# A change to a kernel

A Trainium2 kernel in Tile for eight cores. Each change is traced through the code before it is run; then its result is given, and at the end why.

## The inputs

From the reference program:

~~~python
D_MODEL = 1024
BATCH = 1
SEQ = 512
DEPTH = 1
D_MIX = D_MODEL
D_A = D_MIX // 2
A_GROUPS = 4
A_DH = D_A // A_GROUPS
A_CHUNK = 128
D_B = D_MIX - D_A
B_HEADS = 8
B_DH = D_B // B_HEADS
B_BLOCK = 256
B_TOPK = 3
B_QCHUNK = 64
D_IN_PROJ = 2 * D_A + 3 * D_B
D_PLE = 256
N_GROUPS = 4
EXP_PER_GROUP = 8
N_EXPERTS = N_GROUPS * EXP_PER_GROUP
D_FF_EXP = 256
TOP_K_EXP = 2
MOE_TCHUNK = 2048
EPS = 1e-6
NEG = -1e30
kernel_name = "hymba_gmlp_moba_hiermoe_block"
_drawn_inputs = setup_float32
def setup_float32(seed: int = 0) -> dict:
    key = jax.random.key(0)
    ks = jax.random.split(key, 24)
    f = jnp.float32
    nrm = lambda k, shape, s: jax.random.normal(k, shape, f) * s
    gain = lambda k, shape: 1.0 + 0.05 * jax.random.normal(k, shape, f)
    L = DEPTH
    return {
        "x": jax.random.normal(ks[0], (BATCH, SEQ, D_MODEL), f),
        "p": jax.random.normal(ks[1], (DEPTH, BATCH, SEQ, D_PLE), f),
        "g_mix": gain(ks[2], (L, D_MODEL)),
        "w_in": nrm(ks[3], (L, D_MODEL, D_IN_PROJ), D_MODEL ** -0.5),
        "g_v_a": gain(ks[4], (L, D_A)),
        "w_s": nrm(ks[5], (L, A_GROUPS, A_CHUNK, A_CHUNK), A_CHUNK ** -0.5),
        "b_s": 1.0 + 0.1 * jax.random.normal(ks[6], (L, A_GROUPS, A_CHUNK), f),
        "g_q": gain(ks[7], (L, B_DH)),
        "g_k": gain(ks[8], (L, B_DH)),
        "g_out_a": gain(ks[9], (L, D_A)),
        "g_out_b": gain(ks[10], (L, D_B)),
        "w_out": nrm(ks[11], (L, D_MIX, D_MODEL), D_MIX ** -0.5),
        "g_ffn": gain(ks[12], (L, D_MODEL)),
        "w_group": nrm(ks[13], (L, D_MODEL, N_GROUPS), D_MODEL ** -0.5),
        "w_expert": nrm(ks[14], (L, D_MODEL, N_EXPERTS), D_MODEL ** -0.5),
        "w_gate_e": nrm(ks[15], (L, N_EXPERTS, D_MODEL, D_FF_EXP), D_MODEL ** -0.5),
        "w_up_e": nrm(ks[16], (L, N_EXPERTS, D_MODEL, D_FF_EXP), D_MODEL ** -0.5),
        "w_down_e": nrm(ks[17], (L, N_EXPERTS, D_FF_EXP, D_MODEL), D_FF_EXP ** -0.5),
        "g_ple": gain(ks[18], (L, D_MODEL)),
        "w_ple": nrm(ks[19], (L, D_PLE, D_MODEL), D_PLE ** -0.5),
        "w_ple_gate": nrm(ks[20], (L, D_MODEL, D_MODEL), D_MODEL ** -0.5),
    }
def setup_float32(seed=0):
    import zlib
    import numpy as np
    out = dict(_drawn_inputs(seed))
    spreads = {}
    factors = {'g_ple': 8.0}
    for name, (base, spread) in spreads.items():
        noise = np.random.default_rng([zlib.crc32(name.encode()), seed]).standard_normal(out[name].shape)
        drawn = base * np.exp(spread * noise) if base else spread * noise
        out[name] = __import__('jax').numpy.asarray(drawn.astype(out[name].dtype))
    for name, factor in factors.items():
        out[name] = (out[name] * factor).astype(out[name].dtype)
    return out
def setup_inputs():
    return {k: jnp.asarray(v).astype(jnp.bfloat16) for k, v in setup_float32(0).items()}
~~~

## The kernel

This version passes the check below.

~~~python
import concourse.bass as bass
from concourse import mybir
from concourse.masks import make_identity
BF = mybir.dt.bfloat16
F32 = mybir.dt.float32
U32 = mybir.dt.uint32
I32 = mybir.dt.int32
AF = mybir.ActivationFunctionType
ALU = mybir.AluOpType
AX = mybir.AxisListType.X
ALL = ("core_a", "core_b", "hbm")
GRP = ("core_a", "core_b")
RG = [list(range(8))]
EPS = 1e-6
NEG = -1e30
def input_shard_spec():
    return {
        "p": (None, None, ALL, None),
        "g_v_a": (None, ALL),
        "w_s": (None, GRP, None, None),
        "b_s": (None, GRP, None),
    }
def kernel(tc, ins, outs):
    nc = tc.nc
    V, A, G, T, S = nc.vector, nc.scalar, nc.gpsimd, nc.tensor, nc.sync
    pid = S.partition_id()
    pidv = V.partition_id()
    order = tc.manual_schedule(engines={mybir.EngineType.PE, mybir.EngineType.Activation, mybir.EngineType.DVE})
    with tc.sbuf_pool(name="sb", bufs=1) as sb, tc.psum_pool(name="ps", bufs=1) as ps, order:
        def st(shape, dt, name, tag=None, bufs=1):
            if tag is None:
                return sb.tile(shape, dt, name=name)
            return sb.tile(shape, dt, name=name, tag=tag, bufs=bufs)
        def pt(name):
            return ps.tile([128, 1024], BF, name=name, tag="t", bufs=2)
        def pm(name):
            bank[0] = (bank[0] + 1) % 5
            return ps.tile([128, 512], F32, name=name, tag="m%d" % bank[0], bufs=1)
        def ptf(name):
            return ps.tile([128, 512], F32, name=name, tag="t", bufs=2)
        bank = [0]
        wmb = ps.tile([128, 512], F32, name="wmb", tag="wm", bufs=1)
        def warm(n):
            for _ in range(n):
                T.matmul(wmb[:], lhsT=ones[:], rhs=ones[:].unsqueeze(1).to_broadcast([128, 4, 128]), start=True, stop=True)
        ones = st([128, 128], BF, "ones")
        V.memset(ones[:], 1.0)
        g_raw = st([8, 128], BF, "g_raw")
        A.dma_start(out=g_raw[:], in_=ins["g_mix"][0].rearrange("(k p) -> k p", p=128))
        x_sb = st([128, 4, 1024], BF, "x_sb", "x8")
        xv = ins["x"][0].rearrange("(n p) d -> p n d", p=128)
        for j in range(4):
            S.dma_start(out=x_sb[:, j], in_=xv[:, j])
        w = st([128, 8, 384], BF, "w")
        W = ins["w_in"][0].rearrange("(k p) c -> p k c", p=128)
        own = pid * 64
        S.dma_start(out=w[:, :, 0:64], in_=W[:, :, bass.ds(own, 64)])
        S.dma_start(out=w[:, :, 64:128], in_=W[:, :, bass.ds(512 + own, 64)])
        S.dma_start(out=w[:, :, 128:192], in_=W[:, :, bass.ds(512 + (pid + 1 - 2 * (pid % 2)) * 64, 64)])
        for i in range(3):
            S.dma_start(out=w[:, :, 192 + i * 64:256 + i * 64], in_=W[:, :, bass.ds(1024 + 512 * i + own, 64)])
        idn = st([128, 128], BF, "idn")
        make_identity(nc, idn[:])
        r_raw = st([32, 128], BF, "r_raw")
        V.memset(r_raw[:], 0.0)
        ws_raw = st([128, 128], BF, "ws_raw")
        gv_b = st([128, 64], BF, "gv_b")
        G.dma_start(out=r_raw[24:25, 0:64], in_=ins["g_q"][0:1])
        G.dma_start(out=r_raw[25:26, 0:64], in_=ins["g_k"][0:1])
        G.dma_start(out=r_raw[26:27], in_=ins["b_s"][0])
        G.dma_start(out=ws_raw[:], in_=ins["w_s"][0, 0])
        G.dma_start(out=gv_b[:], in_=ins["g_v_a"][0:1].to_broadcast([128, 64]))
        cmask = st([128, 128], BF, "cmask")
        V.memset(cmask[:], 0.0)
        G.affine_select(out=cmask[:], in_=cmask[:], compare_op=ALU.is_ge, fill=NEG, base=0,
                        pattern=[[-1, 128]], channel_multiplier=1)
        G.dma_start(out=r_raw[0:8], in_=ins["g_ffn"][0].rearrange("(k p) -> k p", p=128))
        G.dma_start(out=r_raw[8:16], in_=ins["g_ple"][0].rearrange("(k p) -> k p", p=128))
        G.dma_start(out=r_raw[16:24, 0:64], in_=ins["g_out_a"][0].rearrange("(k p) -> k p", p=64))
        G.dma_start(out=r_raw[16:24, 64:128], in_=ins["g_out_b"][0].rearrange("(k p) -> k p", p=64))
        epst = st([128, 1], F32, "epst")
        V.memset(epst[:], EPS)
        hones = st([128, 128], BF, "hones")
        V.memset(hones[:], 0.0)
        V.memset(hones[0:64, 0:64], 1.0)
        V.memset(hones[64:128, 64:128], 1.0)
        ltri = st([128, 128], BF, "ltri")
        G.affine_select(out=ltri[:], in_=ones[:], compare_op=ALU.is_gt, fill=0.0, base=0,
                        pattern=[[1, 128]], channel_multiplier=-1)
        zer = st([128, 128], BF, "zer")
        G.memset(zer[:], 0.0)
        yTp = st([128, 8, 384], BF, "yTp")
        G.memset(yTp[:], 0.0)
        iota1 = st([128, 256], BF, "iota1")
        G.iota(iota1[:], pattern=[[1, 256]], base=1, channel_multiplier=0, allow_small_or_imprecise_dtypes=True)
        iota32 = st([64, 32], F32, "iota32")
        G.iota(iota32[:], pattern=[[1, 32]], base=0, channel_multiplier=0, allow_small_or_imprecise_dtypes=True)
        cst = st([1, 8], BF, "cst")
        G.memset(cst[:], 0.0)
        G.memset(cst[:, 4:5], -128.0)
        ni = st([1, 12], I32, "ni")
        G.memset(ni[:], 1)
        off = st([128, 4], F32, "off")
        G.memset(off[:, 0:1], 0.0)
        xe = st([128, 8, 384], BF, "xe")
        G.memset(xe[:, :, 256:384], 0.0)
        xo_raw = st([64, 1024], BF, "xo_raw")
        S.dma_start(out=xo_raw[:], in_=ins["x"][0, bass.ds(own, 64)])
        wo = st([128, 8, 1024], BF, "wo")
        S.dma_start(out=wo[0:64], in_=ins["w_out"][0, 0:512].rearrange("(r p) d -> p r d", p=64))
        S.dma_start(out=wo[64:128], in_=ins["w_out"][0, 512:1024].rearrange("(r p) d -> p r d", p=64))
        wr = st([128, 8, 40], BF, "wr")
        S.dma_start(out=wr[:, :, 0:32], in_=ins["w_expert"][0].rearrange("(k p) e -> p k e", p=128))
        for i in range(2):
            S.dma_start(out=wr[:, :, 32 + 4 * i:36 + 4 * i], in_=ins["w_group"][0].rearrange("(k p) e -> p k e", p=128))
        p_sb = st([64, 256], BF, "p_sb")
        S.dma_start(out=p_sb[:], in_=ins["p"][0, 0])
        wp = st([128, 2, 1024], BF, "wp")
        S.dma_start(out=wp[:], in_=ins["w_ple"][0].rearrange("(k p) d -> p k d", p=128))
        wg = st([128, 4, 8, 256], BF, "wg")
        wu = st([128, 4, 8, 256], BF, "wu")
        wd = st([128, 4, 2, 1024], BF, "wd")
        wpg = st([128, 8, 1024], BF, "wpg")
        slots = {"g": (wg, "w_gate_e"), "u": (wu, "w_up_e"), "d": (wd, "w_down_e")}
        def load_w(names, gate=None, gp=0):
            for nm in names.split():
                if nm[0] == "p":
                    h = int(nm[1])
                    dst = wpg[:, 4 * h:4 * h + 4]
                    src = ins["w_ple_gate"][0, 512 * h:512 * h + 512].rearrange("(k p) d -> p k d", p=128)
                else:
                    t, key = slots[nm[0]]
                    dst = t[:, int(nm[1])]
                    src = ins[key][0, bass.ds(pid + 8 * int(nm[1]), 1)].rearrange("o (k p) f -> p (o k) f", p=128)
                if gate is not None:
                    G.tensor_copy(dst[gp:gp + 1, 0, 0:1], gate)
                S.dma_start(out=dst, in_=src)
        load_w("g0 u0 d0")
        A.preload_act_table_set("natural_log_exp_and_others")
        warm(5)
        t = pt("gt")
        T.transpose(t[:, 0:8], g_raw[:], idn[0:8, 0:8])
        gmx = st([128, 8], F32, "gmx")
        V.tensor_copy(gmx[:], t[:, 0:8])
        xT = st([128, 8, 512], BF, "xT", "xT8")
        junk = st([128, 1024], BF, "junk", "junk")
        ssx = st([128, 4], F32, "ssx")
        for j in range(4):
            t = pt("xt")
            for k in range(8):
                T.transpose(t[:, k * 128:(k + 1) * 128], x_sb[:, j, k * 128:(k + 1) * 128], idn[:])
            V.tensor_tensor(xT[:, :, j * 128:(j + 1) * 128], t[:].rearrange("p (k q) -> p k q", k=8),
                            gmx[:].unsqueeze(2).to_broadcast([128, 8, 128]), op=ALU.mult)
            A.activation(junk[:], x_sb[:, j], AF.Square, accum_out=ssx[:, j:j + 1])
            warm(1)
        rsx = st([128, 4], F32, "rsx")
        lnx = st([128, 4], F32, "lnx")
        A.activation(lnx[:], ssx[:], AF.Ln, bias=epst[:, 0:1], scale=1.0 / 1024)
        A.activation(rsx[:], lnx[:], AF.Exp, scale=-0.5)
        A.preload_act_table(AF.Gelu_apprx_tanh)
        ga = st([128, 4, 192], BF, "ga")
        qkv = st([128, 4, 3, 64], BF, "qkv")
        for i in range(4):
            a = pm("pa")
            for k in range(8):
                T.matmul(a[:, 0:192], lhsT=xT[:, k, i * 128:(i + 1) * 128], rhs=w[:, k, 0:192], start=k == 0, stop=k == 7)
            A.activation(ga[:, i], a[:, 0:192], AF.Gelu_apprx_tanh, scale=rsx[:, i:i + 1])
        gav = ga[:, :, 64:192]
        sqv = st([128, 4, 128], BF, "sqv")
        V.tensor_tensor(sqv[:], gav, gav, op=ALU.mult)
        ssv = st([128, 4], F32, "ssv")
        V.reduce_sum(ssv[:], sqv[:], axis=AX)
        A.preload_act_table_set("natural_log_exp_and_others")
        ssqk = st([128, 4, 2], F32, "ssqk")
        sqk = st([128, 4, 128], BF, "sqk")
        for i in range(4):
            a = pm("pb")
            for k in range(8):
                T.matmul(a[:, 0:192], lhsT=xT[:, k, i * 128:(i + 1) * 128], rhs=w[:, k, 192:384], start=k == 0, stop=k == 7)
            A.activation(sqk[:, i], a[:, 0:128], AF.Square, scale=rsx[:, i:i + 1])
            V.reduce_sum(ssqk[:, i], sqk[:, i].rearrange("p (a b) -> p a b", a=2), axis=AX)
            V.tensor_scalar(qkv[:, i].rearrange("p a b -> p (a b)"), a[:, 0:192], rsx[:, i:i + 1], None, op0=ALU.mult)
        lnq = st([128, 8], F32, "lnq")
        rsqk = st([128, 4, 2], F32, "rsqk")
        A.activation(lnq[:], ssqk[:].rearrange("p i a -> p (i a)"), AF.Ln, bias=epst[:, 0:1], scale=1.0 / 64)
        A.activation(rsqk[:].rearrange("p i a -> p (i a)"), lnq[:], AF.Exp, scale=-0.5)
        t = pt("gt2")
        T.transpose(t[:, 0:32], r_raw[:], idn[0:32, 0:32])
        gT = st([128, 32], F32, "gT")
        V.tensor_copy(gT[:], t[:, 0:32])
        gqk = st([64, 1], F32, "gqk")
        V.scalar_tensor_tensor(out=gqk[:], in0=gT[0:64, 24:25], scalar=0.125, in1=gT[0:64, 25:26], op0=ALU.mult, op1=ALU.mult)
        wst = st([128, 128], BF, "wst")
        G.affine_select(out=ws_raw[:], in_=ws_raw[:], compare_op=ALU.is_ge, fill=0.0, base=0,
                        pattern=[[-1, 128]], channel_multiplier=1)
        t = pt("wt")
        T.transpose(t[:, 0:128], ws_raw[:], idn[:])
        V.tensor_copy(wst[:], t[:, 0:128])
        qn = st([128, 4, 2, 64], BF, "qn")
        V.tensor_tensor(qn[:], qkv[:, :, 0:2], rsqk[:].unsqueeze(3).to_broadcast([128, 4, 2, 64]), op=ALU.mult)
        rsv = st([128, 4], F32, "rsv")
        lnv = st([128, 4], F32, "lnv")
        A.activation(lnv[:], ssv[:], AF.Ln, bias=epst[:, 0:1], scale=1.0 / 128)
        A.activation(rsv[:], lnv[:], AF.Exp, scale=-0.5)
        vn = st([128, 4, 64], BF, "vn")
        for i in range(4):
            V.scalar_tensor_tensor(out=vn[:, i], in0=ga[:, i, 64:128], scalar=rsv[:, i:i + 1], in1=gv_b[:], op0=ALU.mult, op1=ALU.mult)
        warm(7)
        tk = pt("tk")
        tq = pt("tq")
        for a, tt in ((1, tk), (0, tq)):
            for i in range(4):
                T.transpose(tt[0:64, i * 128:(i + 1) * 128], qn[:, i, a], idn[:])
        mx = pm("mx")
        T.matmul(mx[:, 0:256], lhsT=wst[:], rhs=vn[:].rearrange("p i b -> p (i b)"), start=True, stop=True)
        qT = st([64, 512], BF, "qT")
        kT = st([64, 512], BF, "kT")
        A.activation(kT[:], tk[0:64, 0:512], AF.Copy)
        V.tensor_scalar(qT[:], tq[0:64, 0:512], gqk[:, 0:1], None, op0=ALU.mult)
        ya = st([128, 4, 64], BF, "ya")
        V.scalar_tensor_tensor(out=ya[:], in0=mx[:, 0:256].rearrange("p (i b) -> p i b", i=4), scalar=gT[:, 26:27], in1=ga[:, :, 0:64], op0=ALU.add, op1=ALU.mult)
        warm(1)
        nmx = st([128, 4], F32, "nmx")
        rsum = st([128, 4], F32, "rsum")
        rinv = st([128, 4], F32, "rinv")
        pr = {}
        for i in (3, 2, 1, 0):
            n = (i + 1) * 128
            s = pm("sc")
            T.matmul(s[:, 0:n], lhsT=qT[:, i * 128:n], rhs=kT[:, 0:n], start=True, stop=False)
            T.matmul(s[:, i * 128:n], lhsT=idn[:], rhs=cmask[:], start=False, stop=True)
            V.tensor_reduce(nmx[:, i:i + 1], s[:, 0:n], axis=AX, op=ALU.max, negate=True)
            pr[i] = st([128, n], BF, "pr%d" % i)
            A.activation(pr[i][:], s[:, 0:n], AF.Exp, bias=nmx[:, i:i + 1], accum_out=rsum[:, i:i + 1])
        tA = pt("tA")
        tB = pt("tB")
        for i in range(4):
            T.transpose(tB[0:64, 512 + i * 128:512 + (i + 1) * 128], ya[:, i], idn[:])
        warm(3)
        yT = st([128, 512], BF, "yT", "yT")
        o = pm("o")
        prT3 = st([128, 512], BF, "prT3")
        prT2 = st([128, 384], BF, "prT2")
        prT10 = st([128, 384], BF, "prT10")
        prT = [prT10[:, 256:384], prT10[:, 0:256], prT2[:], prT3[:]]
        tpos = [tA[:, 768:896], tA[:, 512:768], tB[:, 0:384], tA[:, 0:512]]
        def norm(i):
            V.reciprocal(rinv[:, i:i + 1], rsum[:, i:i + 1])
            V.tensor_scalar(pr[i][:], pr[i][:], rinv[:, i:i + 1], None, op0=ALU.mult)
        def flip(i):
            for b in range(i + 1):
                T.transpose(tpos[i][:, b * 128:(b + 1) * 128], pr[i][:, b * 128:(b + 1) * 128], idn[:])
        def pv(i):
            for b in range(i + 1):
                T.matmul(o[64:128, i * 128:(i + 1) * 128], lhsT=qkv[:, b, 2], rhs=prT[i][:, b * 128:(b + 1) * 128], start=b == 0, stop=b == i)
        norm(3)
        flip(3)
        norm(2)
        flip(2)
        A.activation(prT2[:], tpos[2], AF.Copy)
        V.tensor_copy(prT3[:], tpos[3])
        norm(1)
        norm(0)
        flip(1)
        flip(0)
        pv(3)
        A.activation(yT[0:64], tB[0:64, 512:1024], AF.Copy)
        V.tensor_copy(prT10[:], tA[:, 512:896])
        pv(2)
        pv(1)
        pv(0)
        A.activation(yT[64:128, 256:512], o[64:128, 256:512], AF.Copy)
        V.tensor_copy(yT[64:128, 0:256], o[64:128, 0:256])
        yr = st([128, 8, 64], BF, "yr")
        with tc.collective(replica_groups=RG, shared_outs=[yr[:]], sems=1) as cc:
            (rv,) = cc.sems
            inc = cc.remote_dma_broadcast_einops(yr[:], yT[:], remote_sem=rv, rearrange="R p (S t) -> S p R t")
            cc.wait_inc(rv, inc, acquire=[yr[:]])
        def bk(g):
            return g.unsqueeze(2).to_broadcast([128, 8, 64])
        def bt(r):
            return r.unsqueeze(1).to_broadcast([128, 8, 64])
        def colsum_rsqrt(s, n, name):
            ln = st([128, 64], F32, name + "l")
            rs = st([128, 64], F32, name + "r")
            A.activation(ln[:], s[:, 0:64], AF.Ln, bias=epst[:, 0:1], scale=1.0 / n)
            A.activation(rs[:], ln[:], AF.Exp, scale=-0.5)
            return rs
        t = pt("xot")
        for k in range(8):
            T.transpose(t[:, k * 64:(k + 1) * 64], xo_raw[:, k * 128:(k + 1) * 128], idn[0:64, 0:64])
        xo = st([128, 8, 64], BF, "xo")
        V.tensor_copy(xo[:].rearrange("p k t -> p (k t)"), t[:, 0:512])
        tpp = pt("tpp")
        for k in range(2):
            T.transpose(tpp[:, k * 64:(k + 1) * 64], p_sb[:, k * 128:(k + 1) * 128], idn[0:64, 0:64])
        pTs = st([128, 2, 64], BF, "pTs")
        V.tensor_copy(pTs[:].rearrange("p k t -> p (k t)"), tpp[:, 0:128])
        warm(1)
        pp = pm("pp")
        for m in range(8):
            for k in range(2):
                T.matmul(pp[:, m * 64:(m + 1) * 64], lhsT=wp[:, k, m * 128:(m + 1) * 128], rhs=pTs[:, k], start=k == 0, stop=k == 1)
        ple = st([128, 8, 64], BF, "ple")
        A.activation(ple[:].rearrange("p m t -> p (m t)"), pp[:], AF.Copy)
        warm(4)
        wrf = st([128, 8, 40], F32, "wrf")
        V.tensor_tensor(wrf[:], wr[:], gT[:, 0:8].unsqueeze(2).to_broadcast([128, 8, 40]), op=ALU.mult)
        ysq = st([128, 8, 64], BF, "ysq", "sq")
        V.tensor_tensor(ysq[:], yr[:], yr[:], op=ALU.mult)
        s = pm("cs")
        for k in range(8):
            T.matmul(s[:, 0:64], lhsT=hones[:], rhs=ysq[:, k], start=k == 0, stop=k == 7)
        rsy = colsum_rsqrt(s, 512, "rsy")
        yg = st([128, 8, 64], F32, "yg")
        V.tensor_tensor(yg[:], yr[:], bk(gT[:, 16:24]), op=ALU.mult)
        yn = st([128, 8, 64], BF, "yn")
        V.tensor_tensor(yn[:], yg[:], bt(rsy[:]), op=ALU.mult)
        load_w("g1 u1 d1", yT[64:65, 0:1], 64)
        warm(5)
        bank[0] = 4
        h = st([128, 8, 64], F32, "h")
        hg = st([128, 8, 64], BF, "hg")
        hsq = st([128, 8, 64], BF, "hsq", "sq")
        ph = [pm("pha"), pm("phb")]
        for hh in range(2):
            m4 = slice(4 * hh, 4 * hh + 4)
            for m in range(4):
                for r in range(8):
                    T.matmul(ph[hh][:, m * 64:(m + 1) * 64], lhsT=wo[:, r, (4 * hh + m) * 128:(4 * hh + m + 1) * 128], rhs=yn[:, r], start=r == 0, stop=r == 7)
            V.tensor_tensor(h[:, m4], ph[hh][:, 0:256].rearrange("p (m t) -> p m t", m=4), xo[:, m4], op=ALU.add)
            V.tensor_tensor(hg[:, m4], h[:, m4], gT[:, 4 * hh:4 * hh + 4].unsqueeze(2).to_broadcast([128, 4, 64]), op=ALU.mult)
            A.activation(hsq[:, m4], h[:, m4], AF.Square)
        snd = st([64, 2, 512], BF, "snd")
        ths = [pt("th0"), pt("th1")]
        ph2 = pm("hs")
        pl = pm("pl")
        lnh = st([64, 1], F32, "lnh")
        rsh = st([64, 1], F32, "rsh")
        cmb = st([64, 33], BF, "cmb")
        hxt = st([128, 2, 4, 512], BF, "hxt", "x8")
        cx = st([128, 4, 33], BF, "cx")
        with tc.collective(replica_groups=RG, shared_outs=[hxt[:, 0], hxt[:, 1], cx[:]], sems=3) as cc:
            incs = []
            for hh in range(2):
                ks = range(4 * hh, 4 * hh + 4)
                for k in ks:
                    T.transpose(ths[hh][0:64, (k % 4) * 128:(k % 4 + 1) * 128], hg[:, k], idn[:])
                for k in ks:
                    T.matmul(pl[0:64, 0:40], lhsT=h[:, k], rhs=wrf[:, k], start=k == 0, stop=k == 7)
                for k in ks:
                    T.matmul(ph2[0:64, 0:1], lhsT=hsq[:, k], rhs=ones[:, 0:1], start=k == 0, stop=k == 7)
                A.activation(snd[:, hh], ths[hh][0:64, 0:512], AF.Copy)
                incs.append(cc.remote_dma_broadcast_einops(hxt[:, hh], snd[:, hh], remote_sem=cc.sems[hh], repeat="R (j p) f -> S (R p) j f", sizes={"j": 4}))
            A.activation(lnh[:], ph2[0:64, 0:1], AF.Ln, bias=epst[0:64, 0:1], scale=1.0 / 1024)
            A.activation(rsh[:], lnh[:], AF.Exp, scale=-0.5)
            A.activation(cmb[:, 32:33], rsh[:], AF.Copy)
            bank[0] = 4
            G0, G1, GU, Y0, Y1 = (pm(n) for n in ("G0", "G1", "GU", "Y0", "Y1"))
            for bk_ in (G0, G1, Y1, GU, Y0):
                T.matmul(bk_[:], lhsT=zer[:], rhs=ones[:].unsqueeze(1).to_broadcast([128, 4, 128]), start=True, stop=True)
            warm(7)
            gm = st([64, 8], F32, "gm")
            gi = st([64, 8], U32, "gi")
            V.max(gm[:], pl[0:64, 32:40])
            V.max_index(gi[:], gm[:], pl[0:64, 32:40])
            pen = st([64, 4], F32, "pen")
            V.tensor_tensor(pen[:], iota32[:, 0:4], gi[:, 0:1].to_broadcast([64, 4]), op=ALU.not_equal)
            em = st([64, 4, 8], F32, "em")
            V.scalar_tensor_tensor(out=em[:], in0=pen[:].unsqueeze(2).to_broadcast([64, 4, 8]), scalar=NEG, in1=pl[0:64, 0:32].rearrange("p (g e) -> p g e", g=4), op0=ALU.mult, op1=ALU.add)
            ngm = st([64, 1], F32, "ngm")
            V.tensor_scalar(ngm[:], gm[:, 0:1], rsh[:, 0:1], -1.0, op0=ALU.mult, op1=ALU.mult)
            e8 = st([64, 8], F32, "e8")
            ei = st([64, 8], U32, "ei")
            emf = em[:].rearrange("p g e -> p (g e)")
            V.max(e8[:], emf)
            dl = st([64, 1], F32, "dl")
            V.tensor_tensor(dl[:], e8[:, 1:2], e8[:, 0:1], op=ALU.subtract)
            gex = st([64, 4], F32, "gex")
            gsum = st([64, 1], F32, "gsum")
            A.activation(gex[:], pl[0:64, 32:36], AF.Exp, bias=ngm[:, 0:1], scale=rsh[:, 0:1], accum_out=gsum[:])
            ex = st([64, 1], F32, "ex")
            A.activation(ex[:], dl[:], AF.Exp, scale=rsh[:, 0:1])
            A.preload_act_table(AF.Silu)
            V.max_index(ei[:], e8[:], emf)
            oh = st([64, 2, 32], F32, "oh")
            V.tensor_tensor(oh[:], iota32[:].unsqueeze(1).to_broadcast([64, 2, 32]), ei[:, 0:2].unsqueeze(2).to_broadcast([64, 2, 32]), op=ALU.is_equal)
            den = st([64, 1], F32, "den")
            V.scalar_tensor_tensor(out=den[:], in0=ex[:], scalar=1.0, in1=gsum[:], op0=ALU.add, op1=ALU.mult)
            c1 = st([64, 32], F32, "c1")
            V.scalar_tensor_tensor(out=c1[:], in0=oh[:, 1], scalar=ex[:, 0:1], in1=oh[:, 0], op0=ALU.mult, op1=ALU.add)
            V.reciprocal(den[:], den[:])
            V.tensor_scalar(cmb[:, 0:32], c1[:], den[:, 0:1], None, op0=ALU.mult)
            incs.append(cc.remote_dma_broadcast_einops(cx[:], cmb[:], remote_sem=cc.sems[2], repeat="R (j p) f -> S (R p) j f", sizes={"j": 4}))
            for hh in range(2):
                cc.wait_inc(cc.sems[hh], incs[hh], acquire=[hxt[:, hh]])
            cc.wait_inc(cc.sems[2], incs[2], acquire=[cx[:]])
        load_w("g2 u2 d2 g3 u3 d3 p0", cmb[0:1, 0:1])
        macc = st([128, 4144], BF, "macc", "xT8")
        pieces = ((0, 4), (4, 2), (6, 2))
        pads = ((0, 16), (2064, 16), (3104, 16))
        for a, n in pads:
            G.memset(macc[:, a:a + n], 0.0)
        def cut(t_, i, pad):
            a_, n_ = pieces[i]
            b_ = 512 * a_ + 16 * i
            return t_[:, b_ + (0 if pad else 16):b_ + 16 + 512 * n_]
        maccs = [cut(macc, i, False).rearrange("p (S m t) -> p S m t", S=8, m=n) for i, (a, n) in enumerate(pieces)]
        cxe = cx[:, :, 0:32].rearrange("p j (g e) -> p j g e", e=8)[:, :, :, bass.ds(pidv, 1)]
        mk = st([128, 4, 4], BF, "mk")
        V.tensor_scalar(mk[:].unsqueeze(3), cxe, 0.0, None, op0=ALU.is_gt)
        mks = st([128, 4], BF, "mks")
        with nc.allow_low_precision("counts up to four"):
            V.reduce_sum(mks[:], mk[:].rearrange("p j e -> p e j"), axis=AX)
        pk = ptf("pk")
        pkv = pk[:, 0:16].rearrange("p (j e) -> p j e", j=4)
        T.matmul(pk[:, 0:16], lhsT=ones[0:1], rhs=ones[0:1, 0:16], start=True, stop=False)
        T.matmul(pk[:, 0:16], lhsT=ltri[:], rhs=mk[:].rearrange("p j e -> p (j e)"), start=False, stop=False)
        for j in range(3):
            T.matmul(pkv[:, j + 1:4], lhsT=ones[:], rhs=mk[:, j:j + 1].to_broadcast([128, 3 - j, 4]), start=False, stop=False)
        for e in range(3):
            T.matmul(pkv[:, :, e + 1:4], lhsT=ones[:], rhs=mks[:, e:e + 1].unsqueeze(1).to_broadcast([128, 4, 3 - e]), start=False, stop=e == 2)
        pn = ptf("pn")
        T.matmul(pn[:, 0:8], lhsT=ones[0:1], rhs=cst[:], start=True, stop=False)
        T.matmul(pn[:, 0:4], lhsT=ones[:], rhs=mks[:], start=False, stop=False)
        for e in range(3):
            T.matmul(pn[:, 4:8 - e], lhsT=ones[:], rhs=mks[:, e:e + 1].to_broadcast([128, 4 - e]), start=False, stop=False)
        T.matmul(pn[:, 4:5], lhsT=ones[:], rhs=mks[:, 3:4], start=False, stop=True)
        rsq = st([128, 4], F32, "rsq")
        V.tensor_copy(rsq[:].unsqueeze(2), cx[:, :, 32:33])
        warm(3)
        rk = st([128, 4, 4], F32, "rk")
        V.tensor_tensor(rk[:], pkv, mk[:], op=ALU.mult)
        prk = st([128, 4], F32, "prk")
        V.reduce_sum(prk[:], rk[:], axis=AX)
        P = st([128, 4, 256], BF, "P")
        for j in range(4):
            V.tensor_scalar(P[:, j, 0:128], iota1[:, 0:128], prk[:, j:j + 1], rsq[:, j:j + 1], op0=ALU.is_equal, op1=ALU.mult)
        V.tensor_scalar(ni[:, 0:5], pn[0:1, 0:5], 64.0, 128.0, op0=ALU.max, op1=ALU.min)
        V.tensor_scalar(ni[:, 5:8], pn[0:1, 5:8], 256.0, None, op0=ALU.min)
        for j in range(4):
            V.tensor_scalar(P[:, j, 128:256], iota1[:, 128:256], prk[:, j:j + 1], rsq[:, j:j + 1], op0=ALU.is_equal, op1=ALU.mult)
        cts = st([1, 8], F32, "cts")
        A.activation(cts[:], pn[0:1, 0:8], AF.Copy)
        for e in range(1, 4):
            A.activation(off[:, e:e + 1], pn[:, 8 - e:9 - e], AF.Copy)
        co = st([128, 4, 4], F32, "co")
        V.tensor_copy(co[:].unsqueeze(3), cxe)
        cw1 = st([128, 4], F32, "cw1")
        V.reduce_sum(cw1[:], co[:], axis=AX)
        tot = st([1, 8], F32, "tot")
        V.tensor_reduce(tot[:, 0:1], cts[:, 0:5], axis=AX, op=ALU.max)
        G.tensor_scalar(tot[:, 2:3], tot[:, 0:1], 128.0, None, op0=ALU.is_gt)
        for i in range(1, 4):
            G.tensor_scalar(tot[:, 3 + i:4 + i], tot[:, 0:1], 128.0 * i, None, op0=ALU.is_gt)
        G.tensor_tensor(tot[:, 4:5], tot[:, 4:5], tot[:, 5:6], op=ALU.add)
        G.tensor_tensor(tot[:, 4:5], tot[:, 4:5], tot[:, 6:7], op=ALU.add)
        G.tensor_scalar(tot[:, 4:5], tot[:, 4:5], 1.0, None, op0=ALU.add)
        G.tensor_scalar(ni[:, 10:11], tot[:, 2:3], 2048.0, 16.0, op0=ALU.mult, op1=ALU.add)
        G.tensor_scalar(ni[:, 11:12], tot[:, 2:3], 1024.0, 16.0, op0=ALU.mult, op1=ALU.add)
        G.tensor_scalar(ni[:, 9:10], tot[:, 2:3], tot[:, 4:5], None, op0=ALU.mult)
        ET = mybir.EngineType
        Q = st([128, 4, 256], BF, "Q")
        for j in range(4):
            V.tensor_scalar(Q[:, j], iota1[:], prk[:, j:j + 1], cw1[:, j:j + 1], op0=ALU.is_equal, op1=ALU.mult)
        def load_regs(eng, et, n, shapes):
            _, v = nc.values_load_multi_w_load_instructions(ni[0:1, 0:n], engines=[et], min_val=0, max_val=256, skip_runtime_bounds_check_because="clamped where they are written")
            r = [eng.shape_register(i) for i in range(len(shapes))]
            for a in range(0, len(r), 4):
                eng.move_shape(r[a:a + 4], [f(v) for f in shapes[a:a + 4]])
            return r, v
        def sh(ap, e):
            return ap.shape_from_register(regs[e])
        def gather(half):
            c0 = half * 128
            for hh, g in enumerate((Y0, Y1) if half else (G0, G1)):
                for j in range(4):
                    for m in range(4):
                        o_, r_ = g[:, m * 128:(m + 1) * 128], P[:, j, c0:c0 + 128]
                        if half:
                            o_, r_ = sh(o_, 4), sh(r_, 4)
                        T.matmul(o_, lhsT=hxt[:, hh, j, m * 128:(m + 1) * 128], rhs=r_, start=j + m == 0, stop=j == 3, skip_group_check=True)
                x_, g_ = xe[:, 4 * hh:4 * hh + 4, c0:c0 + 128], g[:].rearrange("p (m s) -> p m s", m=4)
                if hh:
                    A.activation(x_, g_, AF.Copy)
                else:
                    V.tensor_copy(x_, g_)
        def gate_up(e):
            gu = wmb if e % 2 else GU
            for m, wt in enumerate((wg, wg, wu, wu)):
                f = (m % 2) * 128
                for k in range(8):
                    T.matmul(sh(gu[:, m * 128:(m + 1) * 128], e), lhsT=wt[:, e, k, f:f + 128], rhs=sh(xs[e][:, k, 0:128], e), start=k == 0, stop=k == 7)
            sl = st([128, 256], BF, "sl", "sl", 2)
            A.activation(sl[:], gu[:, 0:256], AF.Silu)
            aT = st([128, 2, 128], BF, "aT", "aT", 2)
            V.tensor_tensor(aT[:].rearrange("p f s -> p (f s)"), gu[:, 256:512], sl[:], op=ALU.mult)
            return aT
        def down(e, aT):
            o_ = start[e - 1] if e else 0
            for hh, y in enumerate((Y0, Y1)):
                for m in range(4):
                    for f in range(2):
                        mm = hh * 4 + m
                        T.matmul(y[:, m * 128:(m + 1) * 128].shape_from_register(regs[e]), lhsT=wd[:, e, f, mm * 128:(mm + 1) * 128], rhs=aT[:, f].shape_from_register(regs[e]), start=f == 0, stop=f == 1)
                yv = y[:].rearrange("p (m s) -> p m s", m=4)
                if hh:
                    A.activation(yTp[:, 4:8, bass.ds(o_, 128)], yv, AF.Copy)
                else:
                    V.tensor_copy(yTp[:, 0:4, bass.ds(o_, 128)], yv)
        Sc = st([128, 2, 512], BF, "Sc")
        ye = st([128, 2, 1024], BF, "ye")
        aT = {}
        gather(0)
        regs, pv_ = load_regs(T, ET.PE, 9, [lambda v, e=e: [(v[8], v[e])] for e in range(5)])
        gather(1)
        _, start = nc.values_load_multi_w_load_instructions(ni[0:1, 5:8], engines=[ET.DVE, ET.Activation], min_val=0, max_val=256, skip_runtime_bounds_check_because="clamped where they are written")
        start = start[::-1]
        xs = {0: xe}
        for e in range(1, 4):
            xs[e] = st([128, 8, 128], BF, "xs%d" % e)
            V.tensor_copy(xs[e][:], xe[:, :, bass.ds(start[e - 1], 128)])
        aT[0] = gate_up(0)
        aT[1] = gate_up(1)
        down(0, aT[0])
        aT[2] = gate_up(2)
        down(1, aT[1])
        tsc = pt("tsc")
        for b in range(2):
            for j in range(4):
                T.transpose(tsc[:, b * 512 + j * 128:b * 512 + (j + 1) * 128], Q[:, j, b * 128:(b + 1) * 128], idn[:])
        for b in range(2):
            V.tensor_copy(Sc[:, b].rearrange("p (R j q) -> p j R q", R=8, j=4), tsc[:, b * 512:b * 512 + 512].rearrange("p (j R q) -> p j R q", j=4, R=8))
        aT[3] = gate_up(3)
        down(2, aT[2])
        _, wmo = nc.values_load_multi_w_load_instructions(ni[0:1, 10:12], engines=[ET.DVE], min_val=16, max_val=2064, skip_runtime_bounds_check_because="one of two constants")
        rmo = [V.shape_register(i) for i in (0, 1, 1)]
        for i in range(2):
            V.move_shape([rmo[i]], [[(1, wmo[i])]])
        npass = nc.values_load(ni[0:1, 9:10], min_val=0, max_val=4, skip_runtime_bounds_check_because="at most four passes")
        down(3, aT[3])
        with tc.If(npass > 0):
            V.memset(macc[:], 0.0)
            rk1 = st([128, 4, 4], F32, "rk1")
            V.tensor_tensor(rk1[:], mk[:], off[:].unsqueeze(1).to_broadcast([128, 4, 4]), op=ALU.mult)
            V.tensor_tensor(rk1[:], rk[:], rk1[:], op=ALU.subtract)
            with tc.For_i(0, 4, 1) as e:
                rke = st([128, 4], F32, "rke")
                V.tensor_copy(rke[:].unsqueeze(2), rk1[:, :, bass.ds(e, 1)])
                coe = st([128, 4], F32, "coe")
                V.tensor_copy(coe[:].unsqueeze(2), co[:, :, bass.ds(e, 1)])
                with tc.For_i(0, npass, 1):
                    Px = P[:, :, 0:128]
                    Qx = P[:, :, 128:256]
                    for j in range(4):
                        V.tensor_scalar(Px[:, j], iota1[:, 0:128], rke[:, j:j + 1], rsq[:, j:j + 1], op0=ALU.is_equal, op1=ALU.mult)
                        V.tensor_scalar(Qx[:, j], iota1[:, 0:128], rke[:, j:j + 1], coe[:, j:j + 1], op0=ALU.is_equal, op1=ALU.mult)
                    V.tensor_scalar(rke[:], rke[:], -128.0, None, op0=ALU.add)
                    xx = xe[:, :, 0:128]
                    for hh in range(2):
                        for j in range(4):
                            T.matmul(G0[:], lhsT=Px[:, j], rhs=hxt[:, hh, j], start=j == 0, stop=j == 3)
                        xr = st([128, 512], BF, "xr", "sq")
                        V.tensor_copy(xr[:], G0[:])
                        tx = pt("tx")
                        for m in range(4):
                            T.transpose(tx[:, m * 128:(m + 1) * 128], xr[:, m * 128:(m + 1) * 128], idn[:])
                        V.tensor_copy(xx[:, 4 * hh:4 * hh + 4], tx[:, 0:512].rearrange("p (m s) -> p m s", m=4))
                    T.matmul(GU[:], lhsT=zer[:], rhs=hxt[:, 0, 0], start=True, stop=False, skip_group_check=True)
                    with tc.For_i(0, 8, 1) as k:
                        for m, wt in enumerate((wg, wu)):
                            T.matmul(GU[:, m * 256:(m + 1) * 256], lhsT=xe[:, bass.ds(k, 1), 0:128], rhs=wt[:, bass.ds(e, 1), bass.ds(k, 1), :], start=False, stop=False, skip_group_check=True)
                    sx = st([128, 256], BF, "sx", "sl", 2)
                    A.activation(sx[:], GU[:, 0:256], AF.Silu)
                    ax = st([128, 256], BF, "ax", "aT", 2)
                    V.tensor_tensor(ax[:], GU[:, 256:512], sx[:], op=ALU.mult)
                    tx = pt("tx")
                    for f in range(2):
                        T.transpose(tx[:, 512 + f * 128:640 + f * 128], ax[:, f * 128:(f + 1) * 128], idn[:])
                    for j in range(4):
                        T.transpose(tx[:, j * 128:(j + 1) * 128], Qx[:, j], idn[:])
                    axT = st([128, 256], BF, "axT", "aT", 2)
                    V.tensor_copy(axT[:], tx[:, 512:768])
                    Sx = st([128, 512], BF, "Sx", "yT")
                    V.tensor_copy(Sx[:].rearrange("p (R j q) -> p j R q", R=8, j=4), tx[:, 0:512].rearrange("p (j R q) -> p j R q", j=4, R=8))
                    yx = st([128, 1024], BF, "yx", "junk")
                    for hh, y in enumerate((Y0, Y1)):
                        for f in range(2):
                            T.matmul(y[:], lhsT=axT[:, f * 128:(f + 1) * 128], rhs=wd[:, bass.ds(e, 1), f, hh * 512:(hh + 1) * 512], start=f == 0, stop=f == 1)
                        V.tensor_copy(yx[:, hh * 512:(hh + 1) * 512], y[:])
                    for m in range(8):
                        g = (G0, G1)[m % 2]
                        T.matmul(g[:], lhsT=yx[:, m * 128:(m + 1) * 128], rhs=Sx[:], start=True, stop=True)
                        mv = maccs[0 if m < 4 else m // 2 - 1]
                        mi = mv[:, :, m if m < 4 else m % 2]
                        V.tensor_tensor(mi, g[:].rearrange("p (S t) -> p S t", S=8), mi, op=ALU.add)
        tyes = [pt("tye0"), pt("tye1")]
        for hh in range(2):
            for b in range(2):
                for m in range(4 * hh, 4 * hh + 4):
                    T.transpose(tyes[b][:, m * 128:(m + 1) * 128], yTp[:, m, b * 128:(b + 1) * 128], idn[:])
                hs_ = slice(512 * hh, 512 * hh + 512)
                if b:
                    A.activation(ye[:, b, hs_], tyes[b][:, hs_], AF.Copy)
                else:
                    V.tensor_copy(ye[:, b, hs_], tyes[b][:, hs_])
        load_w("p1", ye[0:1, 1, 512:513])
        rec = st([128, 8, 8, 64], BF, "rec")
        recs = [rec[:, a:a + n].rearrange("p m t2 t -> p (m t2 t)").rearrange("p (R f) -> p R f", R=8) for a, n in pieces]
        mo = st([128, 4144], BF, "mo", "mo", 1)
        for i in range(3):
            G.memset(cut(mo, i, True)[:, 0:16], 0.0)
        mos = [cut(mo, i, False).rearrange("p (S m t) -> p S m t", S=8, m=n) for i, (a, n) in enumerate(pieces)]
        with tc.collective(replica_groups=RG, shared_outs=[r for r in recs], sems=3) as cc:
            incs = []
            for i, (a, n) in enumerate(pieces):
                for m in range(n):
                    q = pm("q")
                    for b in range(2):
                        T.matmul(q[:], lhsT=ye[:, b, (a + m) * 128:(a + m + 1) * 128], rhs=Sc[:, b], start=b == 0, stop=b == 1)
                    qv = q[:].rearrange("p (S t) -> p S t", S=8)
                    if m % 2:
                        A.activation(mos[i][:, :, m], qv, AF.Copy)
                    else:
                        V.tensor_copy(mos[i][:, :, m], qv)
                V.tensor_copy(cut(mo, i, True).shape_from_register(rmo[i]), cut(macc, i, True).shape_from_register(rmo[i]))
                incs.append(cc.remote_dma_broadcast_einops(recs[i], mos[i].rearrange("p S m t -> p S (m t)"), remote_sem=cc.sems[i], rearrange="R p S f -> S p R f"))
            for i in range(3):
                cc.wait_inc(cc.sems[i], incs[i], acquire=[recs[i]])
        A.preload_act_table_set("natural_log_exp_and_others")
        h2 = st([128, 8, 64], F32, "h2")
        qsq = st([128, 8, 64], BF, "qsq", "sq")
        hp = st([128, 8, 64], BF, "hp")
        s = ptf("cs")
        warm(13)
        for i, (a, n) in enumerate(pieces):
            mm = slice(a, a + n)
            bank[0] = i - 1 if i else 4
            pr2 = pm("pr2")
            for r in range(8):
                T.matmul(pr2[:, 0:n * 64], lhsT=idn[:], rhs=recs[i][:, r], start=r == 0, stop=r == 7)
            V.tensor_tensor(h2[:, mm], pr2[:, 0:n * 64].rearrange("p (m t) -> p m t", m=n), h[:, mm], op=ALU.add)
            V.tensor_tensor(hp[:, mm], h2[:, mm], gT[:, 8 + a:8 + a + n].unsqueeze(2).to_broadcast([128, n, 64]), op=ALU.mult)
            A.activation(qsq[:, mm], h2[:, mm], AF.Square)
        bank[0] = 3
        pg = pm("pg")
        for i, (k0, k1) in enumerate(((0, 4), (4, 8))):
            if i:
                for k in range(8):
                    T.matmul(s[:, 0:64], lhsT=ones[:], rhs=qsq[:, k], start=k == 0, stop=k == 7)
            for m in range(8):
                for k in range(k0, k1):
                    T.matmul(pg[:, m * 64:(m + 1) * 64], lhsT=wpg[:, k, m * 128:(m + 1) * 128], rhs=hp[:, k], start=m + k == 0, stop=m + k == 14, skip_group_check=True)
        rsp = colsum_rsqrt(s, 1024, "rsp")
        A.preload_act_table(AF.Sigmoid)
        z = st([128, 8, 64], F32, "z")
        sg = st([128, 8, 64], BF, "sg")
        oT = st([128, 8, 64], BF, "oT")
        fin = [st([64, 512], BF, "fin%d" % i) for i in range(2)]
        fxt = st([128, 2, 4, 512], BF, "fxt", "x8")
        fx = [fxt[:, 0], fxt[:, 1]]
        ov = outs[0][0].rearrange("(P j) d -> P j d", j=4)
        with tc.collective(replica_groups=RG, shared_outs=fx, sems=2) as cc:
            incs = []
            rb = rsp[:].unsqueeze(1).to_broadcast([128, 4, 64])
            halves = (slice(0, 4), slice(4, 8))
            tos = [pt("to0"), pt("to1")]
            for hh, m4 in enumerate(halves):
                V.tensor_tensor(z[:, m4], pg[:, 256 * hh:256 * hh + 256].rearrange("p (m t) -> p m t", m=4), rb, op=ALU.mult)
                A.activation(sg[:, m4], z[:, m4], AF.Sigmoid)
            for hh, m4 in enumerate(halves):
                V.tensor_tensor(sg[:, m4], sg[:, m4], ple[:, m4], op=ALU.mult)
                V.tensor_tensor(oT[:, m4].rearrange("p m (j q) -> p m q j", j=4), sg[:, m4].rearrange("p m (q j) -> p m q j", j=4), h2[:, m4].rearrange("p m (q j) -> p m q j", j=4), op=ALU.add)
                for m in range(4):
                    T.transpose(tos[hh][0:64, m * 128:(m + 1) * 128], oT[:, 4 * hh + m], idn[:])
            A.activation(fin[0][:], tos[0][0:64, 0:512], AF.Copy)
            V.tensor_copy(fin[1][:], tos[1][0:64, 0:512])
            for hh in range(2):
                incs.append(cc.remote_dma_broadcast_einops(fx[hh], fin[hh][:], remote_sem=cc.sems[hh], repeat="R (j p) f -> S (R p) j f", sizes={"j": 4}))
            for hh in range(2):
                cc.wait_inc(cc.sems[hh], incs[hh], acquire=[fx[hh]])
        for hh in range(2):
            (S if hh else A).dma_start(out=ov[:, :, 512 * hh:512 * hh + 512], in_=fx[hh])
~~~

## The check

Each version is built for the chip and then run in the instruction-level simulator with its race detector on. The run must end, and the outputs must be finite and agree with the reference within bounds. A version can fail by a data race, a semaphore race, a deadlock, NaN or inf, wrong values, a read of memory that it has not written, or a refusal by the build. The simulator fills memory that was never written with NaN and refuses most reads of bytes that still belong to an earlier tile. Tile gives a tile its slot at its first write; tiles of one tag take their slots in the order in which the code first writes them, while other ready work may be reordered; a deadlock over slots is found when the kernel is built.

## Change 1, to the kernel above

~~~diff
--- before.py
+++ after.py
@@ -1,5 +1,6 @@
 import concourse.bass as bass
 from concourse import mybir
+from concourse.libnrt import PhysicalAddress, get_dma_mask_from_physical, logical_to_physical_core_id
 from concourse.masks import make_identity
 BF = mybir.dt.bfloat16
 F32 = mybir.dt.float32
@@ -659,7 +660,7 @@
         fin = [st([64, 512], BF, "fin%d" % i) for i in range(2)]
         fxt = st([128, 2, 4, 512], BF, "fxt", "x8")
         fx = [fxt[:, 0], fxt[:, 1]]
-        ov = outs[0][0].rearrange("(P j) d -> P j d", j=4)
+        ov = outs[0][0].rearrange("(j P) d -> P j d", j=4)
         with tc.collective(replica_groups=RG, shared_outs=fx, sems=2) as cc:
             incs = []
             rb = rsp[:].unsqueeze(1).to_broadcast([128, 4, 64])
@@ -670,14 +671,23 @@
                 A.activation(sg[:, m4], z[:, m4], AF.Sigmoid)
             for hh, m4 in enumerate(halves):
                 V.tensor_tensor(sg[:, m4], sg[:, m4], ple[:, m4], op=ALU.mult)
-                V.tensor_tensor(oT[:, m4].rearrange("p m (j q) -> p m q j", j=4), sg[:, m4].rearrange("p m (q j) -> p m q j", j=4), h2[:, m4].rearrange("p m (q j) -> p m q j", j=4), op=ALU.add)
+                V.tensor_tensor(oT[:, m4], sg[:, m4], h2[:, m4], op=ALU.add)
                 for m in range(4):
                     T.transpose(tos[hh][0:64, m * 128:(m + 1) * 128], oT[:, 4 * hh + m], idn[:])
             A.activation(fin[0][:], tos[0][0:64, 0:512], AF.Copy)
             V.tensor_copy(fin[1][:], tos[1][0:64, 0:512])
-            for hh in range(2):
-                incs.append(cc.remote_dma_broadcast_einops(fx[hh], fin[hh][:], remote_sem=cc.sems[hh], repeat="R (j p) f -> S (R p) j f", sizes={"j": 4}))
-            for hh in range(2):
-                cc.wait_inc(cc.sems[hh], incs[hh], acquire=[fx[hh]])
-        for hh in range(2):
-            (S if hh else A).dma_start(out=ov[:, :, 512 * hh:512 * hh + 512], in_=fx[hh])
+            for arm in tc.SwitchCoreId([ET.Pool, ET.SP, ET.Activation], n=128):
+                rank = arm.logical % 8
+                root = logical_to_physical_core_id(arm.logical - rank, arm.node_id_4)
+                to = PhysicalAddress.from_phys(root, node_id=arm.node_id_4)
+                ranks = [logical_to_physical_core_id(arm.logical - rank + r, arm.node_id_4) for r in range(8)]
+                total = sum(get_dma_mask_from_physical(r, root).bit_count() for r in ranks)
+                half = (rank % 2) * 64
+                for hh in range(2):
+                    cc.remote_dma(fx[hh][half:half + 64, rank // 2], fin[hh][:], remote_sem=cc.sems[hh], pid=to.pnc, routing_id=to.rid,
+                                  dma_engine_mask=get_dma_mask_from_physical(arm.pa.phys, root))
+                if rank == 0:
+                    for hh in range(2):
+                        cc.wait_inc(cc.sems[hh], total, acquire=[fx[hh]])
+                    for hh in range(2):
+                        (S if hh else A).dma_start(out=ov[:, :, 512 * hh:512 * hh + 512], in_=fx[hh])
~~~

### Trace

1. The hunks, in order.
 - Import: adds `PhysicalAddress`, `get_dma_mask_from_physical`, `logical_to_physical_core_id`.
 - `ov`: the view of `outs[0][0]` goes from `(P j) d` to `(j P) d`, with j=4.
 - `oT` add: drops the `(j q) -> q j` permutation. Touches `oT`, `sg`, `h2`, all [128, 4, 64] per half.
 - Final exchange: two broadcasts, two waits and two output DMAs on every core become an arm per core id. Each core sends two unicast DMAs into `fx[hh][half:half+64, rank//2]` of one root. Only `rank == 0` waits on `cc.sems[hh]` and writes `ov`. Touches `fin[0..1]`, `fxt` (tag "x8", one slot), two semaphores and the DRAM output.

2. New names. `ET` is bound by `ET = mybir.EngineType` ahead of `load_regs`, long before this block. `ET.Pool`, `ET.SP` and `ET.Activation` are engine names. The three imported helpers run at trace time on Python integers. Their bodies are not printed, so their exact values are not judged here.

3. Does dropping the permutation still agree with the new view? Before: column j*16+q of `oT` held token 4q+j. The transpose put it in row j*16+q of `fin`, and `"R (j p) f -> S (R p) j f"` placed it at partition R*16+p, slot j. Output row 4P+j = 64R+4p+j, which is right. After: row t of `fin` holds local token t, which is global token 64*rank+t.
 - Rank 0: `half`=0, slot 0, partitions 0..63, output row 0*128+t = t. Correct.
 - Rank 1: `half`=64, slot 0, partitions 64..127, rows 64..127. Correct.
 - Rank 5: `half`=64, slot 2, rows 256+64+t = 320+t = 64*5+t. Correct.
 - Rank 7: `half`=64, slot 3, rows 384+64+t = 448+t. Correct.
The permutation and the view change together, so no token moves.

4. Coverage of `fxt`. Slots 0..3 times halves 0 and 64 are eight disjoint blocks of 64 partitions by 512 columns, for each hh. Together they fill `fx[hh]` = [128, 4, 512]. The root's own arm also sends into its block, with `to` equal to itself, so no block is left unwritten provided that all eight land. Source `fin[hh][:]` is [64, 512] and the destination slice is [64, 512], both bf16. The destination takes its partitions from dim 0 and leaves the rest as a run in the row, as the Trainium skill's DMA rules ask of an SBUF access pattern.

5. Operands of the new add: `oT[:, m4]`, `sg[:, m4]` and `h2[:, m4]` are all [128, 4, 64] in SBUF, starting at partition 0. Two SBUF inputs in the same quadrant are legal on the Vector engine. `oT` is read by `T.transpose(... oT[:, 4 * hh + m] ...)` over 64 contiguous columns. The values are unchanged up to column order.

6. Who writes `fin` before it is sent? `A.activation(fin[0][:] ...)` and `V.tensor_copy(fin[1][:] ...)` both precede the switch, and `fin` is a tracked tile. Tile derives a read-after-write edge into the DMA that reads it. DVE is not among the switch's engines, but it only has to finish the copy before the branch's reader. This closes on those two writes and on Tile generating the semaphores.

7. Does the semaphore count meet all eight sends? Sender r uses `dma_engine_mask=get_dma_mask_from_physical(arm.pa.phys, root)`. The root sums `bit_count()` of `get_dma_mask_from_physical(r, root)` over eight `ranks`. The same function is called with the same arguments, if `arm.pa.phys` is what `logical_to_physical_core_id(arm.logical, arm.node_id_4)` returns. For r = rank, `arm.logical - rank + r` is `arm.logical`, so the two descriptions name one core. The Trainium skill says that each participating engine's last descriptor posts one increment after its own data. A sum of participating engines is then the count at which every block has landed. If two bits are set per sender, 8*2 = 16; a wait for 16 passes only with all eight complete. Whether `remote_dma` posts exactly one per mask bit is not printed.

8. Can different increments meet one wait? `cc.sems[0]` receives only hh=0 sends and `cc.sems[1]` only hh=1 sends. The awaited value is the full sum, so no partial set of senders reaches it. Ranks 1 to 7 receive none of these sends and call no `cc.wait_inc`, so none of them waits for something that never comes. For rank 0 the wait depends on seven peers whose sends sit in their own arms and need nothing from rank 0 past the collective's readiness. No cycle appears.

9. Is the destination free when a remote write lands? `fxt` reuses tag "x8", last held by `hxt`. `hxt` is read by `gather` and, in the overflow loop, by `G0` matmuls and the `GU` zeroing. All are earlier on every core. The destination is still declared in `shared_outs=fx` under `replica_groups=RG`, which is what ties the root's release of the slot to the peers' sends. `remote_dma` is called on the same `cc`. The handshake's internals are not printed, but the declaration covers the same bytes as before.

10. Output DMA on the root. Both `wait_inc` calls with `acquire=[fx[hh]]` precede `S`/`A` `dma_start`, and both engines are in the switch's list. The two DMAs write disjoint column ranges 0..511 and 512..1023 of `ov`. The innermost run is 512 contiguous bf16 elements on each side. No race between them.

11. Arms. `n=128` traces 128 bodies, of which one executes per core; `rank = arm.logical % 8`, so 16 traced arms contain the wait. Those arms are exclusive, so an `fx` acquire occurs once at run time. For core 3, the root is `arm.logical - 3`. The arms are a block scheduled as a unit, and nothing follows it, so no later instruction is displaced. Does the builder demand that every path acquire its shared outputs? The printed lines do not decide it.

12. Outputs on ranks 1 to 7. Before, every core ran both `dma_start` calls and had the full result. Now `if rank == 0:` leaves `outs` unwritten on seven cores. If the comparison reads each core's copy, unwritten DRAM is NaN. The program prints only `input_shard_spec`; nothing printed says which core's output is compared. The check speaks of the outputs agreeing with the reference, and the root holds a complete output. This is the largest open point, and it would show as NaN.

13. Space. `fin`, `fxt`, `oT` and the PSUM tiles keep their shapes, and no tile is added.

14. Weighing. Layout, coverage, semaphore totals and ordering all close on the printed lines. The riskiest new access is the unicast into `fx[hh][half:half + 64, rank // 2]`, closed by `cc.wait_inc(cc.sems[hh], total, acquire=[fx[hh]])` with the total formed from the same masks. The remaining doubt is the unwritten output on seven cores, followed by the builder's treatment of a collective acquired in only some arms. With no printed line that turns either into a failure, the forecast is a pass at moderate confidence.

Verdict before the run: it passes the check (chance of passing: 62 in 100).

### Result

The version passed the check.

## Why change 1 passed

A near version read memory that it had not written, or went out of bounds:

~~~text
concourse.bass_interp.WorkerFailure: Worker process crashed during simulation: 4 (exit code 1), 6 (exit code 1)
Worker 4 raised RuntimeError: Attempt to read data for sbuf tensor fxt_1494 (id: 150) accessed memory that's potentially conflicting with
- hxt_642 (line 34, id: 87)
(The other workers' errors are in this exception's `raised`, and on stderr.)
~~~

From that version to this one:

~~~diff
--- before.py
+++ after.py
@@ -677,5 +677,5 @@
             A.activation(fin[0][:], tos[0][0:64, 0:512], AF.Copy)
             V.tensor_copy(fin[1][:], tos[1][0:64, 0:512])
-            for arm in tc.SwitchCoreId([mybir.EngineType.Pool], n=128):
+            for arm in tc.SwitchCoreId([ET.Pool, ET.SP, ET.Activation], n=128):
                 rank = arm.logical % 8
                 root = logical_to_physical_core_id(arm.logical - rank, arm.node_id_4)
@@ -690,4 +690,4 @@
                     for hh in range(2):
                         cc.wait_inc(cc.sems[hh], total, acquire=[fx[hh]])
-        for hh in range(2):
-            (S if hh else A).dma_start(out=ov[:, :, 512 * hh:512 * hh + 512], in_=fx[hh])
+                    for hh in range(2):
+                        (S if hh else A).dma_start(out=ov[:, :, 512 * hh:512 * hh + 512], in_=fx[hh])
~~~

The easiest place to break is the read of `fx[hh]` on cores where nothing fills it. Only the root receives the eight pushes, and `cc.wait_inc(cc.sems[hh], total, acquire=[fx[hh]])` stands under `if rank == 0:`. That call executes nothing; it makes the root's later reads of `fx[hh]` wait for `total`. The version holds because both `dma_start` calls that read `fx[hh]` stand under the same `if`, inside the arm, with `ET.SP` and `ET.Activation` added to the switch for the queues that issue them.

The near version left the two DMAs after the switch, so every core ran them. Its message names workers 4 and 6, neither of them rank 0, and prints worker 4's error: reading `fxt` touched bytes potentially conflicting with `hxt`, the earlier tile of tag "x8". On those cores no push had written `fxt`, so the bytes still counted as `hxt`'s. The rule comes from the check's text: most reads of bytes that still belong to an earlier tile are refused.

On the root the eight blocks of 64 partitions by 512 columns cover each `fx[hh]`, and the new `(j P) d` view matches the unpermuted `oT`. That a root-only output satisfies the comparison is shown by the pass alone.

On a chip. No chip run of this version is shown, and a pass in the simulator leaves that open.

The trace in hindsight. The forecast was right. Steps 3, 4, 7 and 10 carried it: layout, coverage, total and the root's output DMAs.

Step 8, "so none of them waits for something that never comes", holds, but its "rank 0 the wait" and step 10's ordering treat `cc.wait_inc` as an executed wait; it executes nothing and makes the later reads of `fx[hh]` wait. Step 12's "unwritten DRAM is NaN" on seven cores was left open; the pass settles that this is accepted. The pass also settles step 11's doubt about an acquire in some arms. Step 7's one count per mask bit and step 9's handshake rested on unprinted lines. The trace did not say that a read of `fx` outside the arm would meet `hxt`'s bytes on the other cores.

To carry over. When a broadcast becomes a push to one root and the other cores do not write the receive buffer themselves, check that every read of it stands in the root's arm, since on the other cores its bytes were never written or still belong to an earlier tile.
